# A change to a kernel

A Trainium2 kernel in raw Bass. Each change is traced through the code before it is run; then its result is given, and at the end why.

## The inputs

From the reference program:

~~~python
D_MODEL = 1024
BATCH = 1
SEQ = 256
DEPTH = 2
GRID_W = 64
CTX_LEN = 256
N_MIXERS = 2
HEAD_DIM = 64
NORM_EPS = 1e-6
ATTN_SCALE = HEAD_DIM ** -0.5
A_HEADS = 16
A_KV_HEADS = 4
A_GROUP = A_HEADS // A_KV_HEADS
A_WIDTH = A_HEADS * HEAD_DIM
A_KV_WIDTH = A_KV_HEADS * HEAD_DIM
A_IN = 2 * A_WIDTH + 2 * A_KV_WIDTH
ROPE_THETA = 10000.0
ROPE_AXIS_DIM = HEAD_DIM // 2
ROPE_HALF = ROPE_AXIS_DIM // 2
Q_BLOCK = 128
B_HEADS = 16
B_WIDTH = B_HEADS * HEAD_DIM
B_IN = 4 * B_WIDTH
WIN_R = 8
WIN_C = 16
N_A_LAYERS = (DEPTH + N_MIXERS - 1) // N_MIXERS
N_B_LAYERS = DEPTH // N_MIXERS
N_HEADS = 16
HEAD_DIM_2 = D_MODEL // N_HEADS
MOBA_BLOCK = 256
MOBA_TOPK = 3
N_BUCKETS = 32
MAX_DISTANCE = 128
D_FF = 2816
N_EXPERTS = 8
TOP_K = 2
D_FF_EXPERT = 3584
N_DENSE = (DEPTH + 1) // 2
N_MOE = DEPTH // 2
RMS_EPS = 1e-6
NEG_BIG = -1e30
_drawn_inputs = setup_inputs
def setup_inputs(seed=0):
    out = dict(first_inputs(seed))
    for name, value in second_inputs(seed + 1).items():
        if name != "x":
            out[name + "_2"] = value
    return out
def setup_inputs(seed=0):
    import zlib
    import numpy as np
    out = dict(_drawn_inputs(seed))
    spreads = {}
    factors = {'norm_g': 8.0,
     'a_q_norm_g': 4.456,
     'a_k_norm_g': 8.0,
     'b_rpb': 34.095,
     'final_norm_2': 7.937}
    for name, (base, spread) in spreads.items():
        noise = np.random.default_rng([zlib.crc32(name.encode()), seed]).standard_normal(out[name].shape)
        drawn = base * np.exp(spread * noise) if base else spread * noise
        out[name] = __import__('jax').numpy.asarray(drawn.astype(out[name].dtype))
    for name, factor in factors.items():
        out[name] = (out[name] * factor).astype(out[name].dtype)
    return out
~~~

## The kernel

This version passes the check below. Parts that the changes do not touch are left out, as marked.

~~~python
from contextlib import ExitStack
import numpy as np
import concourse.bass as bass
from concourse import mybir
ALU = mybir.AluOpType
ACT = mybir.ActivationFunctionType
AX = mybir.AxisListType
F32 = mybir.dt.float32
F32R = mybir.dt.float32r
I32 = mybir.dt.int32
U32 = mybir.dt.uint32
P = 128
D = 1024
CH = D // P
TOK = 256
TT = TOK // P
HEADS, HD = 16, 64
PAIRS = HEADS // 2
KVH = 4
GRID_W = 64
# ... lines 21 to 24 left out
EXP, FE = 8, 3584
# ... lines 26 to 32 left out
MAXOVER = 3
UV = 42
V_NORM, V_BMOD, V_MIX, V_FFN, V_C = 0, 16, 64, 80, 96
NVEC = 112
def shape_constants():
# ... lines 38 to 46 left out
    c0 = np.clip(col - 8, 0, GRID_W - 16)[:, None]
    kc = np.arange(GRID_W)[None, :]
    near = np.where((kc >= c0) & (kc < c0 + 16), 0.0, NEG)
    strict = (k < q).astype(f)
# ... lines 51 to 61 left out
K_ID, K_NEAR, K_STRICT, K_NEGS, K_CAUSAL, K_END = 0, 128, 192, 320, 448, 832
def build(nc, A, out, dbg=None, stop=None):
    scratch = nc.dram_tensor("t5_rows", [HEADS, T5W], F32, kind="Internal").ap()
# ... lines 65 to 69 left out
    units, at, unit_at = [], {}, {}
    def columns(name, w, blocks=None):
        at.setdefault(name, len(units))
        for cb in blocks or range(w.shape[1] // 512):
            for half in range(2):
                unit_at[name, cb, half] = len(units)
                rows, cols = slice(half * 512, half * 512 + 512), slice(cb * 512, cb * 512 + 512)
# ... lines 77 to 79 left out
    for cb in range(5):
# ... lines 81 to 105 left out
    blocks_of = {"a_in": [4] * 5, "a_out": [4] * 2, "b_in": [4] * 8, "b_out": [2] * 2, "qkv0": [4, 4, 4, 4, 2, 2],
                 "o0": [2] * 2, "qkv1": [4, 4, 4, 4, 2, 2], "o1": [2] * 2}
    group_engine, group_at = [], {}
# ... lines 109 to 111 left out
        group_at[name] = len(group_engine)
# ... lines 113 to 128 left out
        for cb, n in enumerate(blocks_of[name]):
# ... lines 130 to 137 left out
    last_unit = {k: unit_at[k, len(v) - 1, 1] for k, v in blocks_of.items()}
    last_unit["ff"] = ff_at[2, HF - 1]
    def emptied_by(g):
        return group_engine[g], group_engine[:g + 1].count(group_engine[g])
    top = ExitStack()
    with top:
        semaphores = {}
        def sem(name):
            if name not in semaphores:
                semaphores[name] = top.enter_context(nc.semaphore(name))
            return semaphores[name]
# ... lines 149 to 154 left out
        xs = sb("xs", [P, 2 * TT, D])
        ident = sb("ident", [P, K_END])
        near, strict = ident[:, K_NEAR:K_STRICT], ident[:, K_STRICT:K_NEGS]
        negstrict, causal = ident[:, K_NEGS:K_CAUSAL], ident[:, K_CAUSAL:K_END]
        eye = ident[:, 0:P]
        vec_t = sb("vec_t", [P, NVEC])
        ones = sb("ones", [P, TOK])
        stat = sb("stat", [P, 16])
# ... lines 163 to 173 left out
        h_lo = sb("h_lo", [P, CH, 2 * TOK], F32R, ahead)
        prob = sb("prob", [P, 3, 512], F32, ahead)
# ... lines 176 to 224 left out
        y_e = sb("y_e", [P, D])
# ... lines 226 to 249 left out
        visit_units += [(1, 0, 0), (1, 0, 1), (2, NJ - 1, 0), (2, NJ - 1, 1)]
        NV = len(visit_units)
        last_units = [u for u in visit_units if u[:2] != (1, 0)]
# ... lines 253 to 260 stand in the diff
        def unit_view(ring, n, a):
            return ring[:, n % NRAW, :].rearrange("p (a n) -> p a n", a=a)
        landed = [sem(f"weights_landed_{i}") for i in range(NRAW)]
        hi_ready, lo_ready, w_used = sem("w_hi_ready"), sem("w_lo_ready"), sem("w_used")
        x_landed = [sem(f"expert_weights_landed_{i}") for i in range(6)]
# ... lines 266 to 268 left out
        emptied = {"act": sem("bank_emptied_act"), "dve": sem("bank_emptied_dve")}
        def attention_plan():
# ... lines 271 to 279 left out
            plans["a"] = ua
            plans["b"] = [u for u in ua if u[2] < PAIRS]
            plans["s"] = [(h, [(0, 0, 0, P, 0), (1, P, 0, TOK, P)], h // 2) for h in range(HEADS)]
# ... lines 283 to 290 stand in the diff
        def key_operand(st, h, k0, n):
            par = h % 2 * HD
            if st == "a":
                return k_a[par:par + HD, h // 4, k0:k0 + n]
            return (k_b if st == "b" else k_2)[par:par + HD, h // 2, k0:k0 + n]
# ... lines 296 to 299 left out
        norm_tiles = {"n0": 4, "n1": 4, "f1": 2, "n2": 2, "n3": 2, "n4": 2, "n5": 2, "n6": 2}
        whole = ("n0", "n1", "n2", "n3", "n4")
        signals = {"squares": norm_tiles, "mean": {st: 1 for st in norm_tiles}, "root": {st: 1 for st in norm_tiles},
# ... lines 303 to 311 left out
        stage_sem = {role: sem(role) for role in signals}
        def reached(st, role, n):
            stages = list(signals[role])
            return stage_sem[role], sum(signals[role][s] for s in stages[:stages.index(st)]) + n
# ... lines 316 to 319 left out
        def softplus_slot(h):
            return softplus[:, h % 4, 0:T5W]
        def weight_slot(h):
            return stick[:, h % 4, 0:T5W]
# ... lines 324 to 338 left out
        def _(sp):
# ... lines 340 to 358 left out
            def load_t5_bias(heads):
                sp.wait_ge(sem("t5_rows_stored"), 16)
                for h in heads:
                    if h >= BIAS_RING:
                        sp.wait_ge(sem("m_bias_used"), h - BIAS_RING + 1)
                    for t, c0, n in ((0, 0, P), (1, P, TOK)):
                        src = bass.AP(scratch.tensor, h * T5W + P * (1 - t), [[1, P], [1, n]])
                        sp.dma_start(bias_t[:, h % BIAS_RING, c0:c0 + n], src).then_inc(sem(f"bias_landed_{h % BIAS_RING}"), 16)
# ... lines 367 to 373 stand in the diff
                    load_near_bias(range(BIAS_RING, HEADS))
                if n == at["o0"]:
                    sp.wait_ge(sem("f1_x_done"), 2)
                    load_t5_bias(range(BIAS_RING))
                if n == at["o1"] + 3:
                    load_t5_bias(range(BIAS_RING, HEADS))
                load_unit(n)
            if stop:
                sp.wait_ge(sem({"a": "a_x_done", "b": "b_x_done", "f": "bank_emptied_dve"}[stop]), {"a": 8, "b": 4, "f": x_done_in("o1")[1]}[stop])
                sp.dma_start(out[0].rearrange("(t p) d -> p t d", p=P), xs[:, 0:TT, :]).then_inc(sem("stored"), 16)
                sp.wait_ge(sem("stored"), 16)
                return
            def load_expert_unit(v, n, kind, j, half, e):
# ... lines 387 to 392 left out
                sp.dma_start(ring6(raw, raw_x, n, 4), src).then_inc(x_landed[n % 6], 16)
# ... lines 394 to 403 left out
            last_visit = sp.value_load(ids[0:1, 12:13], min_val=EXP - 1, max_val=EXP + MAXOVER - 1)
# ... lines 405 to 412 left out
            sp.dma_start(out[0].rearrange("(t p) d -> p t d", p=P), xs[:, TT:2 * TT, :]).then_inc(sem("stored"), 16)
            sp.wait_ge(sem("stored"), 16)
        @block.scalar
        def _(act):
# ... lines 417 to 420 left out
            rows = [(V_NORM, A["norm_g"].rearrange("l (c p) -> (l c) p", p=P)),
# ... lines 422 to 448 left out
            nc.scalar.activation(prob[0:HEADS, 0, 0:T5W], bank[7][0:HEADS, 0:T5W], ACT.Copy).then_inc(sem("t5_copied"), 1)
            act.wait_ge(sem("t5_copied"), 1)
            act.dma_start(scratch, prob[0:HEADS, 0, 0:T5W]).then_inc(sem("t5_rows_stored"), 16)
            act.wait_ge(sem("vec_t_ready"), 1)
            nc.scalar.activation(silu_c[:].rearrange("p c w -> p w c"),
                                 vec_t[:, V_C:V_C + 2 * CH].rearrange("p (w c) -> p w c", w=2),
# ... lines 455 to 463 left out
                nc.scalar.activation(mod_row_of(cb), mod_bank(l, cb)[0:4, :], ACT.Copy).then_inc(sem("mod_row_ready"), 1)
            for cb in range(6):
# ... lines 466 to 474 stand in the diff
                                         accum_out=stat[:, t:t + 1]).then_inc(stage_sem["squares"], 1)
                if read_before is not None:
                    wait_used(act, read_before)
                for c in range(CH):
                    act.wait_ge(*reached(st, "h_full", c + 1))
                    nc.scalar.activation(h_hi[:, c, 0:tiles * P], work[:, c % 2, 0:tiles * P], ACT.Copy).then_inc(stage_sem["h_hi"], 1)
            def linear(name, blocks, per_block, evac, after=None):
                g0 = group_at[name]
                for cb in range(blocks):
                    split(unit_at[name, cb, 1] + 3)
                    for i in range(per_block[cb]):
                        g = g0 + sum(per_block[:cb]) + i
                        act.wait_ge(product, g + 1)
                        evac(cb, i, bank[g % 4]).then_inc(emptied["act"], 1)
                    if after:
                        after(cb)
# ... lines 491 to 500 stand in the diff
                        if st != "s" and i >= 3:
                            act.wait_ge(*reached(st, "prob_turned", i - 2))
                        if st == "s":
                            a = softplus_slot(i)
                            act.wait_ge(*reached("s", "scores", i + 1))
# ... lines 506 to 515 stand in the diff
                                last = nc.scalar.activation(prob[:, i % 3, c0:c0 + nk], s[:, c0:c0 + nk], ACT.Exp,
# ... lines 517 to 522 stand in the diff
                        act.wait_ge(*reached(st, "prob_turned", u + 1))
                        if u >= 2:
                            act.wait_ge(*reached(st, "mixed", u - 1))
                        nc.scalar.activation(prob_t[:, u % 2, 0:w], bank[T_BANK[u % 2]][:, 0:w], ACT.Copy)\
                          .then_inc(stage_sem["prob_t"], 1)
                    u = i - SPLIT_LAG[st]
                    if u in ends:
# ... lines 530 to 536 stand in the diff
                    if j >= 3:
                        act.wait_ge(sem("a_qk_normed"), j - 2)
                    if cb < 2:
                        return nc.scalar.activation(prob[:, j % 3, :], b[:], ACT.Copy)
                    nc.scalar.activation(v_a[:, i, :], b[:, 256:512], ACT.Copy)
                    return nc.scalar.activation(prob[:, j % 3, 0:256], b[:, 0:256], ACT.Copy)
                return nc.scalar.activation(z_a[:, (cb - 3) * 4 + i, :], b[:], ACT.Silu)
            def turn_a(cb):
# ... lines 545 to 548 left out
                if 1 <= cb <= 3:
                    for tt in range(4):
# ... lines 551 to 553 left out
                        cols = slice(tt * P, (tt + 1) * P)
                        if cb - 1 < 2:
                            last = nc.scalar.activation(q_a[:, (cb - 1) * 4:cb * 4, cols], src, ACT.Copy, scale=HD ** -0.5)
                        else:
                            last = nc.scalar.activation(k_a[:, :, cols], src, ACT.Copy)
# ... lines 559 to 563 left out
            linear("a_in", 5, [4] * 5, evac_a, turn_a)
            attention("a")
            split(at["a_out"] + 4)
# ... lines 567 to 573 stand in the diff
                c = cb % 2 * 4 + i
                if cb < 2:
                    return nc.scalar.activation(q_b[:, c, :].rearrange("p (t n) -> p t n", t=TT), flipped(b),
# ... lines 577 to 582 left out
            linear("b_in", 8, [4] * 8, evac_b)
            attention("b")
            split(at["b_out"] + 4)
# ... lines 586 to 593 stand in the diff
                                     accum_out=stat[:, t:t + 1]).then_inc(stage_sem["squares"], 1)
            def evac_qkv(flip):
                def evac(cb, i, b):
# ... lines 597 to 599 left out
                        return nc.scalar.activation(q_2[:, c, :].rearrange("p (t n) -> p t n", t=TT), src,
                                                    ACT.Copy, scale=HD ** -0.5)
                    if cb < 4:
# ... lines 603 to 614 stand in the diff
                act.wait_ge(product, g0 + 2 * j + 1)
                if j >= 2:
                    act.wait_ge(emptied["dve"], emptied_by(g0 + 2 * j - 3)[1])
                nc.scalar.activation(hid_s[:, j % 2, :], bank[(g0 + 2 * j) % 4][:], ACT.Silu).then_inc(emptied["act"], 1)
                split(ff_at[3, j] + 3)
                act.wait_ge(emptied["dve"], emptied_by(g0 + 2 * j + 1)[1])
                if j >= 2:
                    wait_used(act, ff_at[2, j - 2])
# ... lines 623 to 646 stand in the diff
                for half in range(2):
                    act.wait_ge(sem("n5_turned"), 2 * t + half + 1)
                    nc.scalar.activation(y_e[:, half * 512:(half + 1) * 512], bank[6 + half][:], ACT.Copy).then_inc(sem("n5_turned_kept"), 1)
# ... lines 650 to 652 left out
            nc.scalar.activation(gates[:, :, 1], gates[:, :, 0], ACT.Exp).then_inc(sem("gap_exp"), 1)
# ... lines 654 to 666 left out
            last_visit = act.value_load(ids[0:1, 12:13], min_val=EXP - 1, max_val=EXP + MAXOVER - 1)
            def visit(v, last):
# ... lines 669 to 672 left out
                for n, kind, j, half in steps:
# ... lines 674 to 688 left out
                    if kind == 2 and j == NJ - 1:
                        act.wait_ge(x_split_free, v * NV + n + 7)
                        nc.scalar.activation(y_e[:, half * 512:(half + 1) * 512], bank[4 + half][:], ACT.Copy).then_inc(sem("y_ready"), 1)
                    if not last or n + 6 < NV:
                        round_unit(v, n + 6)
            with act.Fori(0, last_visit) as v:
# ... lines 695 to 702 stand in the diff
            last_count = {}
            def then(ins, name):
                last_count[name] = last_count.get(name, 0) + 1
                ins.then_inc(sem(name), 1)
                dve.wait_ge(sem(name), last_count[name])
            def split(upto):
                while state["split"] < min(upto, NS):
                    m = state["split"]
                    dve.wait_ge(hi_ready, m + 1)
                    nc.vector.tensor_tensor(w_lo[:, m % NSPLIT, :], raw[:, m % NRAW, :],
                                            w_hi[:, m % NSPLIT, :].bitcast(F32), ALU.subtract).then_inc(lo_ready, 1)
# ... lines 714 to 735 left out
            def add_mod_bias(l, cb):
                dve.wait_ge(sem("mod_turned"), 4 * l + cb + 1)
                b = vec_t[:, V_BMOD + 24 * l + 4 * cb:V_BMOD + 24 * l + 4 * cb + 4]
                nc.vector.tensor_tensor(mod[:, l, 4 * cb:4 * cb + 4, :], mod_bank(l, cb)[:, 0:8].rearrange("p (c w) -> p c w", w=2),
                                        b.unsqueeze(2).broadcast_to([P, 4, 2]), ALU.add).then_inc(sem("mod_ready"), 1)
# ... lines 741 to 753 left out
                dve.wait_ge(*reached(st, "squares", tiles))
# ... lines 755 to 758 left out
            def norm(st, tiles, scale, shift, read_before):
                r = roots(st, tiles)
                for t in range(tiles):
                    nc.vector.tensor_scalar(diag[:, t, :], eye, r[:, t:t + 1], None, ALU.mult).then_inc(stage_sem["diag"], 1)
                if read_before is not None:
                    wait_used(dve, read_before)
                width = tiles * P
                def rest(c):
                    dve.wait_ge(*reached(st, "h_hi", c + 1))
                    dve.wait_ge(*reached(st, "h_full", c + 1))
                    nc.vector.tensor_tensor(h_lo[:, c, 0:width], work[:, c % 2, 0:width],
                                            h_hi[:, c, 0:width].bitcast(F32), ALU.subtract).then_inc(stage_sem["h_lo"], 1)
                for c in range(CH):
                    dve.wait_ge(*reached(st, "transposed", c + 1))
                    if c >= 2:
                        dve.wait_ge(*reached(st, "h_lo", c - 1))
                    for w in range(tiles // TT):
                        cols = slice(w * TOK, (w + 1) * TOK)
                        if shift:
                            last = nc.vector.tensor_scalar(work[:, c % 2, cols], bank[4 + c % 4][:, cols], scale(c, w),
                                                           shift(c, w), ALU.mult, ALU.add)
                        else:
                            last = nc.vector.tensor_scalar(work[:, c % 2, cols], bank[4 + c % 4][:, cols], scale(c, w),
                                                           None, ALU.mult)
                    last.then_inc(stage_sem["h_full"], 1)
                    if c:
                        rest(c - 1)
                rest(CH - 1)
            def add_gates(n0, n1):
                for n in range(n0, n1):
                    dve.wait_ge(sem("gate_spread"), n + 1)
                    if n < 4:
                        dve.wait_ge(sem("gate_bias_landed"), 32)
                    else:
                        dve.wait_ge(sem("gate_bias_1_landed"), 16)
                    g = gate_b[:, n // 2 % 2, n % 2 * 512:(n % 2 + 1) * 512]
                    nc.vector.tensor_tensor(g, bank[4 + n % 4][:], g, ALU.add).then_inc(sem("gate_ready"), 1)
            def attention(st, gate, read_before):
# ... lines 797 to 799 left out
                def finish(i):
                    u = i - lag - 2
                    if u in ends:
                        p = ends[u]
                        dve.wait_ge(*reached(st, "mixed", u + 1))
                        if p >= 2:
                            dve.wait_ge(*reached(st, "out_hi", p - 1))
                            dve.wait_ge(*reached(st, "out_lo", p - 1))
# ... lines 808 to 813 left out
                        ins.then_inc(stage_sem["gated"], 1)
                    u = i - SPLIT_LAG[st] - 1
                    if u in ends:
# ... lines 817 to 819 left out
                        dve.wait_ge(*reached(st, "out_hi", p + 1))
                        dve.wait_ge(*reached(st, "gated", p + 1))
                        nc.vector.tensor_tensor(dst, work[:, 2 + p % 2, 0:TOK], hi.bitcast(F32), ALU.subtract)\
                          .then_inc(stage_sem["out_lo"], 1)
                for i in range(n + SPLIT_LAG[st] + 2):
                    if st == "s":
                        finish(i)
                    if i < n:
                        h, segs, _ = plan[i]
                        s = bank[S_BANK[st][i % len(S_BANK[st])]]
                        dve.wait_ge(*reached(st, "scores", i + 1))
                        if st == "s":
                            w = T5W
# ... lines 833 to 841 stand in the diff
                            ins = nc.vector.tensor_tensor_scan(o[:, w - 1:P - 1:-1], ones[:, 0:TOK], a[:, w - 1:P - 1:-1], 0.0,
# ... lines 843 to 852 stand in the diff
                                ins = nc.vector.tensor_tensor(s[:, 0:TOK], s[:, 0:TOK], near_bias(h)[:, segs[0][0], :], ALU.add)
                                ins.then_inc(sem("b_bias_used"), 1)
                                dve.wait_ge(sem("b_bias_used"), i + 1)
                            if st == "m":
                                dve.wait_ge(sem("m_bias_ready"), h + 1)
                                ins = nc.vector.tensor_tensor(s[:, 0:T5W], s[:, 0:T5W], bias_t[:, h % BIAS_RING, :], ALU.add)
                                ins.then_inc(sem("m_bias_used"), 1)
                                dve.wait_ge(sem("m_bias_used"), i + 1)
                            if i >= 4:
                                dve.wait_ge(*reached(st, "exp", i - 3))
                            for j, (t, q0, k0, nk, c0) in enumerate(segs):
                                last = nc.vector.tensor_reduce(negmax[:, i % 4, j:j + 1], s[:, c0:c0 + nk], AX.X, ALU.max, negate=True)
                            last.then_inc(stage_sem["negmax"], 1)
                    u = i - 1
                    if st != "s" and 0 <= u < n:
                        segs = plan[u][1]
                        dve.wait_ge(*reached(st, "exp", u + 1))
# ... lines 870 to 873 left out
                        last.then_inc(stage_sem["prob"], 1)
                    if st != "s":
                        finish(i)
            def residual(name, st, tiles, gates):
                g0 = group_at[name]
                for cb in range(2):
                    split(at[name] + 2 * cb + 4)
                    cols = slice(cb * 512, (cb + 1) * 512)
                    for t in range(tiles):
                        g = g0 + cb * tiles + t
                        dve.wait_ge(product, g + 1)
                        x = xs[:, t, cols]
                        if gates:
                            tmp = work[:, g % 2, :]
                            if g - g0 >= 2:
                                dve.wait_ge(sem(st + "_x_done"), g - g0 - 1)
                            ins = nc.vector.tensor_tensor(tmp, bank[g % 4][:], gate_b[:, gates(t), cols], ALU.mult)
                            ins.then_inc(emptied["dve"], 1)
                            dve.wait_ge(emptied["dve"], emptied_by(g)[1])
                            ins = nc.vector.tensor_tensor(x, x, tmp, ALU.add)
                        else:
                            ins = nc.vector.tensor_tensor(x, x, bank[g % 4][:], ALU.add)
                            ins.then_inc(emptied["dve"], 1)
# ... lines 897 to 905 stand in the diff
                    if cb == 3:
                        add_mod_bias(1, cb)
# ... lines 908 to 910 left out
                for tt in range(4):
                    j = 4 * cb + tt
                    sq, qn = prob_t[:, 0, 0:w], work[:, 0, 0:w]
                    src = prob[:, j % 3, 0:w]
                    dst = qk_slot(j)
                    dve.wait_ge(emptied["act"], group_at["a_in"] + j + 1)
# ... lines 917 to 922 left out
                    nc.vector.tensor_scalar(v, ss, 1.0 / HD, EPS, ALU.mult, ALU.add).then_inc(sem("a_qk_mean"), 1)
                    dve.wait_ge(sem("a_qk_root"), j + 1)
                    ins = nc.vector.tensor_tensor(per_head(qn), per_head(src), r.unsqueeze(2).broadcast_to([P, heads, HD]), ALU.mult)
# ... lines 926 to 931 left out
                    if tt < TT:
# ... lines 933 to 940 left out
                        for a in range(2):
                            for half in range(2):
                                ins = nc.vector.tensor_tensor(o5[:, :, a, half, :], q5[:, :, a, 1 - half, :],
                                                              sgn[:, a, half, :].unsqueeze(1).broadcast_to([P, heads, 16]), ALU.mult)
                        then(ins, "a_qk_rotated")
                        for o in outs:
                            ins = nc.vector.tensor_tensor(o, per_head(t1), per_head(t2), ALU.add)
                    else:
                        for o in outs:
                            ins = nc.vector.tensor_tensor(o, per_head(qn), qk_g[:, kind, :].unsqueeze(1).broadcast_to([P, heads, HD]), ALU.mult)
# ... lines 951 to 953 left out
            def gate_a(p, b, o):
                w = p // PAIRS
                return nc.vector.tensor_tensor(o, b[:, 0:TOK], z_a[:, p % PAIRS, w * TOK:(w + 1) * TOK], ALU.mult)
            dve.wait_ge(emptied["act"], group_at["a_out"])
            attention("a", gate_a, last_unit["a_in"])
            gains(1)
            dve.wait_ge(sem("gate_ready"), 4)
            residual("a_out", "a", 4, lambda t: t // TT)
# ... lines 962 to 970 stand in the diff
            dve.wait_ge(emptied["act"], emptied_by(group_at["b_in"] + 31)[1])
            attention("b", gate_bx, last_unit["b_in"])
            dve.wait_ge(sem("gate_ready"), 6)
            residual("b_out", "b", 2, lambda t: 0)
# ... lines 975 to 978 left out
            for t in range(TT):
                nc.vector.scalar_tensor_tensor(xs[:, t, :], xs[:, t, :], r[:, t:t + 1], gate_b[:, 1, :], ALU.mult, ALU.mult)\
                  .then_inc(sem("f1_x_done"), 1)
            dve.wait_ge(sem("f1_x_done"), 2)
# ... lines 983 to 988 left out
            g0 = group_at["ff"]
            for j in range(HF):
                split(ff_at[1, j] + 3)
                split(ff_at[3, j] + 3)
                dve.wait_ge(product, g0 + 2 * j + 2)
                dve.wait_ge(emptied["act"], emptied_by(g0 + 2 * j)[1])
# ... lines 995 to 997 left out
                nc.vector.tensor_tensor(hid_f[:, j % 2, :], hid_s[:, j % 2, :], bank[(g0 + 2 * j + 1) % 4][:], ALU.mult)\
                  .then_inc(emptied["dve"], 1)
                dve.wait_ge(emptied["dve"], emptied_by(g0 + 2 * j + 1)[1])
# ... lines 1001 to 1007 left out
            wait_used(dve, last_unit["ff"])
            for t in range(TT):
                for half in range(2):
                    x = xs[:, t, half * 512:(half + 1) * 512]
                    nc.vector.tensor_tensor(x, x, bank[4 + 2 * t + half][:], ALU.add).then_inc(sem("ff_x_done"), 1)
            dve.wait_ge(sem("ff_x_done"), 4)
# ... lines 1014 to 1032 left out
                dve.nop().then_inc(sem("x_added"), 1)
# ... lines 1034 to 1081 left out
            for i in range(MAXOVER):
                link(nc.vector.scalar_tensor_tensor(over_hot[:, i, :], over[:, 3, :], float(i), over[:, 1, :], ALU.is_equal, ALU.mult))
                for q in range(6):
                    ins = nc.vector.tensor_tensor(over_tmp[:, i, q, :], over_hot[:, i, :], facts[:, q, :], ALU.mult)
# ... lines 1086 to 1088 left out
            for i in range(MAXOVER):
                ins = nc.vector.tensor_tensor(over_tmp[:, i, 0, :], over_hot[:, i, :], count, ALU.mult)
# ... lines 1091 to 1107 left out
            def gathered(n):
                for b in range(2):
                    dve.wait_ge(sem("xe_hi_ready"), 2 * n + b - 1)
                    cols = slice(4 * b, 4 * b + 4)
# ... lines 1112 to 1119 left out
            last_visit = dve.value_load(ids[0:1, 12:13], min_val=EXP - 1, max_val=EXP + MAXOVER - 1)
# ... lines 1121 to 1141 left out
                    dve.wait_ge(sem("x_combined"), v * 4 + i + 1)
                    x = xs[:, i % 2, i // 2 * 512:(i // 2 + 1) * 512]
                    nc.vector.tensor_tensor(x, x, bank[(3, 6, 7, 2)[i]][:], ALU.add).then_inc(sem("x_added"), 1)
# ... lines 1145 to 1168 left out
            pool.wait_ge(sem("a_x_done"), 8)
# ... lines 1170 to 1195 left out
            pool.wait_ge(sem("f1_x_done"), 2)
# ... lines 1197 to 1203 left out
        def _(pe):
# ... lines 1205 to 1210 left out
            nc.tensor.transpose(bank[6][:, 0:NVEC], work[0:NVEC, 0, 0:P], eye[0:NVEC, 0:NVEC]).then_inc(sem("vec_turned"), 1)
# ... lines 1212 to 1245 left out
            def norm(st, tiles):
                pe.wait_ge(*reached(st, "diag", tiles))
                for c in range(CH):
                    if c >= 4:
                        pe.wait_ge(*reached(st, "h_lo", c - 3))
                    for t in range(tiles):
# ... lines 1252 to 1265 stand in the diff
                                who, n = emptied_by(g + i - 4)
                                pe.wait_ge(emptied[who], n)
                            b = bank[(g + i) % 4]
                            for c in range(4):
                                k = 4 * half + c
                                first_, last_ = half == 0 and c == 0, half == 1 and c == 3
                                if f[0] == "rows":
                                    cols = slice(f[1] * P, (f[1] + 1) * P)
                                    ins = three(b[:], h_hi[:, k, cols], h_lo[:, k, cols], hi[:, c, :], lo[:, c, :], first_, last_)
                                else:
                                    cols = slice(f[1] * P, (f[1] + 1) * P)
                                    ins = three(b[:, 0:f[2]], hi[:, c, cols], lo[:, c, cols], h_hi[:, k, 0:f[2]], h_lo[:, k, 0:f[2]],
                                                first_, last_)
                            if half:
                                ins.then_inc(product, 1)
                        if not half:
                            ins.then_inc(w_used, 1)
                    g += len(form)
                    if after:
                        after(cb)
            def attention(st):
                plan, lag = plans[st], LAG[st]
                starts, n = group_starts(st), len(plan)
                for i in range(n + lag + 1):
                    if i < n:
# ... lines 1291 to 1293 left out
                        if i >= ring:
                            if st == "s":
                                pe.wait_ge(sem("s_log_weight"), i - ring + 1)
                            else:
                                pe.wait_ge(*reached(st, "exp", i - ring + 1))
# ... lines 1299 to 1305 stand in the diff
                        pe.wait_ge(*reached(st, "prob", u + 1))
                        if u >= 2:
                            pe.wait_ge(*reached(st, "prob_t", u - 1))
                        w = sum(x[3] for x in plan[u][1])
                        source = weight_slot(u) if st == "s" else prob[:, u % 3, :]
                        for k in range(w // P):
                            last = nc.tensor.transpose(bank[T_BANK[u % 2]][:, k * P:(k + 1) * P], source[:, k * P:(k + 1) * P], eye)
                        last.then_inc(stage_sem["prob_turned"], 1)
                    u = i - lag - 1
                    if 0 <= u < n:
                        h, segs, p = plan[u]
                        par = h % 2 * HD
                        if u in starts and p >= 2:
                            pe.wait_ge(*reached(st, "gated", p - 1))
                        pe.wait_ge(*reached(st, "prob_t", u + 1))
                        b = bank[O_BANK[p % 2]]
                        for t, q0, k0, nk, c0 in segs:
                            for k in range(nk // P):
                                last = nc.tensor.matmul(b[par:par + HD, t * P:(t + 1) * P], value_operand(st, h, k0 // P + k),
                                                        prob_t[:, u % 2, c0 + k * P:c0 + (k + 1) * P],
                                                        start=(k == 0), stop=(k == nk // P - 1))
                        last.then_inc(stage_sem["mixed"], 1)
                pe.wait_ge(*reached(st, "out_lo", max(group_ends(st).values()) + 1))
            def spread_gates(w, n0):
                for half in range(2):
                    nc.tensor.matmul(bank[4 + (n0 + half) % 4][:], spread[:, w * P:(w + 1) * P], gate_row[:, half * 512:(half + 1) * 512],
                                     start=True, stop=True).then_inc(sem("gate_spread"), 1)
            rows = lambda n: [("rows", t) for t in range(n)]
# ... lines 1334 to 1339 stand in the diff
                turn_qk(cb)
                if cb < 4:
                    turn_mod(1, cb)
            def turn_qk(cb):
                if not 1 <= cb <= 3:
                    return
                for tt in range(4):
                    j = 4 * (cb - 1) + tt
                    pe.wait_ge(sem("a_qk_done"), j + 1)
                    if j >= 3:
                        pe.wait_ge(sem("a_qk_kept"), j - 2)
# ... lines 1351 to 1360 stand in the diff
            attention("a")
            linear("a_out", 2, lambda cb: rows(4))
# ... lines 1363 to 1377 stand in the diff
            norm("n3", 2)
            g0 = group_at["ff"]
# ... lines 1380 to 1392 left out
            for j in range(HF):
                for kind in (1, 3):
                    m = ff_at[kind, j]
                    g = g0 + 2 * j + (kind == 3)
                    pe.wait_ge(lo_ready, m + 1)
                    who, n = emptied_by(g - 4)
                    pe.wait_ge(emptied[who], n)
# ... lines 1400 to 1405 stand in the diff
                    ins.then_inc(product, 1)
                if j:
# ... lines 1408 to 1414 stand in the diff
            if done("f"):
                return
            pe.wait_ge(product, len(group_engine))
            pe.wait_ge(*x_done_in("o1"))
# ... lines 1419 to 1470 left out
            last_visit = pe.value_load(ids[0:1, 12:13], min_val=EXP - 1, max_val=EXP + MAXOVER - 1)
# ... lines 1472 to 1482 left out
                            pe.wait_ge(sem("x_added"), v * 4 + 4)
# ... lines 1484 to 1506 left out
                                     start=True, stop=True).then_inc(sem("x_combined"), 1)
# ... lines 1508 to 1515 left out
def kernel(**inputs):
# ... lines 1517 to 1521 left out
    A = {k: nc.dram_tensor("in_" + k, a.shape, mybir.dt.from_np(a.dtype), kind="ExternalInput").ap() for k, a in arrays.items()}
# ... lines 1523 to 1526 left out
~~~

## The check

Each version is built for the chip and then run in the instruction-level simulator with its race detector on. The run must end, and the outputs must be finite and agree with the reference within bounds. A version can fail by a data race, a semaphore race, a deadlock, NaN or inf, wrong values, a read of memory that it has not written, or a refusal by the build. The simulator fills memory that was never written with NaN and refuses most reads of bytes that still belong to an earlier tile.

## Change 1, to the kernel above

~~~diff
--- before.py
+++ after.py
@@ -253,8 +253,8 @@
         LEAD = 2
         def visit_steps(last):
             return [(LEAD + k, *u) for k, u in enumerate(last_units if last else visit_units)]
-        def x_done_in(name):
-            return emptied["dve"], emptied_by(group_at[name] + sum(blocks_of[name]) - 1)[1]
+        def x_done_in(name, t=TT - 1):
+            return emptied["dve"], emptied_by(group_at[name] + sum(blocks_of[name]) - 1)[1] - (TT - 1 - t)
         def wait_used(eng, m):
             name, n = used_by[m]
             eng.wait_ge(sem(name), n)
@@ -283,8 +283,8 @@
             plans["m"] = plans["s"]
             return plans
         plans = attention_plan()
-        LAG = {"a": 2, "b": 2, "s": 5, "m": 2}
-        SPLIT_LAG = {"a": 4, "b": 4, "s": 9, "m": 4}
+        LAG = {"a": 2, "b": 2, "s": 3, "m": 2}
+        SPLIT_LAG = {"a": 4, "b": 4, "s": 5, "m": 4}
         def query_operand(st, h, q0):
             par = h % 2 * HD
             return {"a": q_a, "b": q_b}.get(st, q_2)[par:par + HD, h // 2, q0:q0 + P]
@@ -367,7 +367,7 @@
             for n in range(NS):
                 if (done("a") and n == at["b_in"] + 2) or (done("b") and n == at["qkv0"] + 2):
                     break
-                if n == at["b_out"]:
+                if n == at["b_out"] + 2:
                     wait_used(sp, unit_at["b_in", 5, 1])
                     load_near_bias(range(BIAS_RING))
                 if n == at["b_out"] + 3:
@@ -466,9 +466,9 @@
                 split(at["mod0"] + 2 * cb + 4)
                 keep_mod_row(0, cb)
             def norm(st, tiles, x_done, read_before):
-                act.wait_ge(*x_done)
                 act.wait_ge(sem("t5_rows_stored"), 16)
                 for t in range(tiles):
+                    act.wait_ge(*x_done(t))
                     if t:
                         act.wait_ge(*reached(st, "squares", t))
                     nc.scalar.activation(prob[:, 0:2, :].rearrange("p a n -> p (a n)"), xs[:, t, :], ACT.Square,
@@ -491,10 +491,9 @@
             def attention(st):
                 plan, lag = plans[st], LAG[st]
                 ends, n = group_ends(st), len(plan)
+                if st == "s":
+                    nc.scalar.preload_act_table_set("natural_log_exp_and_others")
                 for i in range(n + SPLIT_LAG[st] + 1):
-                    if st == "s" and 4 <= i < n + 4:
-                        act.wait_ge(sem("s_log_weight"), i - 3)
-                        nc.scalar.activation(weight_slot(i - 4), weight_slot(i - 4), ACT.Exp).then_inc(stage_sem["prob"], 1)
                     if i < n:
                         h, segs, _ = plan[i]
                         s = bank[S_BANK[st][i % len(S_BANK[st])]]
@@ -506,10 +505,8 @@
                             nc.scalar.activation(a, s[:, 0:T5W], ACT.Abs).then_inc(sem("s_abs"), 1)
                             act.wait_ge(sem("s_abs"), i + 1)
                             nc.scalar.activation(a, a, ACT.Exp, scale=-1.0).then_inc(sem("s_exp_abs"), 1)
-                            if i % 4 == 3:
-                                for k in range(i - 3, i + 1):
-                                    act.wait_ge(sem("s_exp_abs"), k + 1)
-                                    nc.scalar.activation(softplus_slot(k), softplus_slot(k), ACT.Ln, bias=1.0).then_inc(sem("s_log1p"), 1)
+                            act.wait_ge(sem("s_exp_abs"), i + 1)
+                            nc.scalar.activation(a, a, ACT.Ln, bias=1.0).then_inc(sem("s_log1p"), 1)
                         else:
                             act.wait_ge(*reached(st, "negmax", i + 1))
                             for j, (t, q0, k0, nk, c0) in enumerate(segs):
@@ -517,6 +514,9 @@
                                                             bias=negmax[:, i % 4, j:j + 1],
                                                             accum_out=total[:, i % 4, j:j + 1])
                             last.then_inc(stage_sem["exp"], 1)
+                    if st == "s" and 1 <= i <= n:
+                        act.wait_ge(sem("s_log_weight"), i)
+                        nc.scalar.activation(weight_slot(i - 1), weight_slot(i - 1), ACT.Exp).then_inc(stage_sem["prob"], 1)
                     u = i - lag
                     if 0 <= u < n:
                         w = sum(x[3] for x in plan[u][1])
@@ -530,7 +530,7 @@
                         p = ends[u]
                         act.wait_ge(*reached(st, "gated", p + 1))
                         nc.scalar.activation(out_hi(p, h_hi), gated_slot(p), ACT.Copy).then_inc(stage_sem["out_hi"], 1)
-            norm("n0", 4, (sem("x_landed"), 32), None)
+            norm("n0", 4, lambda t: (sem("x_landed"), 32), None)
             def evac_a(cb, i, b):
                 if cb < 3:
                     j = 4 * cb + i
@@ -567,7 +567,7 @@
             split(at["b_in"] + 2)
             if done("a"):
                 return
-            norm("n1", 4, (sem("a_x_done"), 8), last_unit["a_out"])
+            norm("n1", 4, lambda t: (sem("a_x_done"), 5 + t), last_unit["a_out"])
             def flipped(b):
                 return b[:, 0:TOK].rearrange("p (t n) -> p t n", t=TT)[:, :, ::-1]
             def evac_b(cb, i, b):
@@ -586,8 +586,8 @@
             split(at["qkv0"] + 2)
             if done("b"):
                 return
-            act.wait_ge(sem("b_x_done"), 4)
             for t in range(TT):
+                act.wait_ge(sem("b_x_done"), 3 + t)
                 if t:
                     act.wait_ge(*reached("f1", "squares", t))
                 nc.scalar.activation(prob[:, 0:2, :].rearrange("p a n -> p (a n)"), xs[:, t, :], ACT.Square,
@@ -603,12 +603,12 @@
                         return nc.scalar.activation(k_2[:, c, :], b[:, 0:TOK], ACT.Copy)
                     return nc.scalar.activation(v_2[:, i, (cb - 4) * 512:(cb - 3) * 512], b[:], ACT.Copy)
                 return evac
-            norm("n2", 2, (sem("f1_x_done"), 2), last_unit["b_out"])
+            norm("n2", 2, lambda t: (sem("f1_x_done"), 1 + t), last_unit["b_out"])
             linear("qkv0", 6, [4, 4, 4, 4, 2, 2], evac_qkv(False))
             attention("s")
             split(at["o0"] + 4)
             split(at["ff"] + 2)
-            norm("n3", 2, x_done_in("o0"), last_unit["o0"])
+            norm("n3", 2, lambda t: x_done_in("o0", t), last_unit["o0"])
             g0 = group_at["ff"]
             for j in range(HF):
                 split(ff_at[1, j] + 3)
@@ -623,24 +623,24 @@
                 nc.scalar.activation(hid_hi[:, j % 2, :], hid_f[:, j % 2, :], ACT.Copy).then_inc(sem("ff_hid_hi"), 1)
                 split(ff_at[1, min(j + 1, HF - 1)] + 2)
             split(at["qkv1"] + 2)
-            norm("n4", 2, (sem("ff_x_done"), 4), last_unit["ff"])
+            norm("n4", 2, lambda t: (sem("ff_x_done"), 2 * t + 2), last_unit["ff"])
             linear("qkv1", 6, [4, 4, 4, 4, 2, 2], evac_qkv(True))
             split(NS - 1)
             attention("m")
             split(NS)
             if done("f"):
                 return
-            def squares(st, tiles):
+            def squares(st, tiles, x_done, scratch):
                 for t in range(tiles):
+                    act.wait_ge(*x_done(t))
                     if t:
                         act.wait_ge(*reached(st, "squares", t))
-                    nc.scalar.activation(y_e[:], xs[:, t, :], ACT.Square, accum_out=stat[:, t:t + 1]).then_inc(stage_sem["squares"], 1)
+                    nc.scalar.activation(scratch(t), xs[:, t, :], ACT.Square, accum_out=stat[:, t:t + 1]).then_inc(stage_sem["squares"], 1)
             def round_unit(v, n):
                 act.wait_ge(x_landed[n % 6], v * (16 * NV // 6) + 16 * (n // 6 + 1))
                 act.wait_ge(x_split_free, v * NV + n + 1)
                 nc.scalar.activation(ring6(w_hi, w_hi_x, n, 1)[:, 0, :], ring6(raw, raw_x, n, 1)[:, 0, :], ACT.Copy).then_inc(x_hi_ready, 1)
-            act.wait_ge(*x_done_in("o1"))
-            squares("n5", TT)
+            squares("n5", TT, lambda t: x_done_in("o1", t), lambda t: y_e[:])
             for n in range(3):
                 round_unit(0, n)
             for t in range(TT):
@@ -695,8 +695,7 @@
                 visit(v, False)
             with act.Fori(last_visit, last_visit + 1) as v:
                 visit(v, True)
-            act.wait_ge(sem("x_added"), last_visit * 4 + 8)
-            squares("n6", TT)
+            squares("n6", TT, lambda t: (sem("x_added"), last_visit * 4 + 7 + t), lambda t: xs[:, TT + t, :])
         @block.vector
         def _(dve):
             state = {"split": 0}
@@ -833,9 +832,6 @@
                             a, o = softplus_slot(i), weight_slot(i)
                             dve.wait_ge(sem("s_log1p"), i + 1)
                             then(nc.vector.scalar_tensor_tensor(a, s[:, 0:w], 0.0, a, ALU.max, ALU.add), "s_full_softplus")
-                            a3 = a.rearrange("p (b k) -> p b k", b=3)[:, ::2, :]
-                            then(nc.vector.tensor_tensor(a3, a3, strict.unsqueeze(1).broadcast_to([P, 2, P]), ALU.mult),
-                                 "s_past_softplus")
                             if i >= 4:
                                 dve.wait_ge(*reached("s", "prob_turned", i - 3))
                             nc.vector.tensor_tensor_scan(o[:, P - 1::-1], ones[:, 0:P], a[:, P - 1::-1], 0.0, ALU.mult, ALU.add)
@@ -843,10 +839,7 @@
                                                                ALU.mult, ALU.add)
                             ins.then_inc(sem("s_softplus"), 1)
                             dve.wait_ge(sem("s_softplus"), i + 1)
-                            then(nc.vector.tensor_tensor(o, s[:, 0:w], o, ALU.subtract), "s_unmasked")
-                            o3 = o.rearrange("p (b k) -> p b k", b=3)[:, ::2, :]
-                            nc.vector.tensor_tensor(o3, o3, negstrict.unsqueeze(1).broadcast_to([P, 2, P]), ALU.add)\
-                              .then_inc(sem("s_log_weight"), 1)
+                            nc.vector.tensor_tensor(o, s[:, 0:w], o, ALU.subtract).then_inc(sem("s_log_weight"), 1)
                         else:
                             if st == "b":
                                 dve.wait_ge(sem("b_bias_ready"), h + 1)
@@ -897,9 +890,10 @@
                             continue
                         ins.then_inc(sem(st + "_x_done"), 1)
             norm("n0", 4, lambda c, w: gain[:, 0, c, w:w + 1], lambda c, w: mod[:, 0, c, w:w + 1], None)
-            add_gates(0, 4)
             for cb in range(5):
                 split(unit_at["a_in", cb, 1] + 3)
+                if cb == 0:
+                    add_gates(0, 4)
                 ahead_to = unit_at["a_in", cb + 1, 1] + 1 if cb < 4 else at["a_out"] + 2
                 if cb >= 3:
                     split(ahead_to)
@@ -962,9 +956,10 @@
             if done("a"):
                 return
             norm("n1", 4, lambda c, w: gain[:, 1, c, w:w + 1], lambda c, w: mod[:, 1, c, w:w + 1], last_unit["a_out"])
-            add_gates(4, 6)
             for cb in range(8):
                 split(at["b_in"] + 2 * cb + 4)
+                if cb == 0:
+                    add_gates(4, 6)
             def gate_bx(p, b, o):
                 unflip = lambda ap: ap.rearrange("p (t n) -> p t n", t=TT)
                 return nc.vector.tensor_tensor(unflip(o), unflip(b[:, 0:TOK])[:, :, ::-1], unflip(z_b[:, p, :]), ALU.mult)
@@ -1252,14 +1247,16 @@
                         last = nc.tensor.matmul(bank[4 + c % 4][:, t * P:(t + 1) * P], xs[:, t, c * P:(c + 1) * P], diag[:, t, :],
                                                 start=True, stop=True)
                     last.then_inc(stage_sem["transposed"], 1)
-                pe.wait_ge(*reached(st, "h_lo", CH))
-            def linear(name, blocks, forms, after=None):
+                pe.wait_ge(*reached(st, "h_lo", CH // 2))
+            def linear(name, blocks, forms, after=None, st=None):
                 g = group_at[name]
                 for cb in range(blocks):
                     form = forms(cb)
                     for half in range(2):
                         m = unit_at[name, cb, half]
                         pe.wait_ge(lo_ready, m + 1)
+                        if st and cb == 0 and half:
+                            pe.wait_ge(*reached(st, "h_lo", CH))
                         hi, lo = unit_view(w_hi, m, 4), unit_view(w_lo, m, 4)
                         for i, f in enumerate(form):
                             if half == 0 and g + i >= 4:
@@ -1299,7 +1296,9 @@
                         b = bank[S_BANK[st][i % len(S_BANK[st])]]
                         for t, q0, k0, nk, c0 in segs:
                             last = nc.tensor.matmul(b[:, c0:c0 + nk], query_operand(st, h, q0),
-                                                    key_operand(st, h, k0, nk), start=True, stop=True)
+                                                    key_operand(st, h, k0, nk), start=True, stop=st != "s")
+                            if st == "s":
+                                last = nc.tensor.matmul(b[:, c0 + nk - P:c0 + nk], eye, negstrict, start=False, stop=True)
                         last.then_inc(stage_sem["scores"], 1)
                     u = i - lag
                     if 0 <= u < n:
@@ -1334,6 +1333,10 @@
             cols = lambda n: [("cols", i, n) for i in range(4)]
             norm("n0", 4)
             def turn_a(cb):
+                if cb == 0:
+                    spread_gates(0, 0)
+                    spread_gates(1, 2)
+                    pe.wait_ge(sem("gate_ready"), 4)
                 for c in mod_after[cb]:
                     for half in range(2):
                         mod_unit(1, c, half)
@@ -1351,10 +1354,7 @@
                     for k in range(4):
                         last = nc.tensor.transpose(bank[4 + j % 3][:, k * P:(k + 1) * P], qk_slot(j)[:, k * P:(k + 1) * P], eye)
                     last.then_inc(sem("a_qk_turned"), 1)
-            spread_gates(0, 0)
-            spread_gates(1, 2)
-            pe.wait_ge(sem("gate_ready"), 4)
-            linear("a_in", 5, lambda cb: rows(4) if cb < 3 else cols(2 * TOK), turn_a)
+            linear("a_in", 5, lambda cb: rows(4) if cb < 3 else cols(2 * TOK), turn_a, "n0")
             pe.wait_ge(sem("a_qk_kept"), 12)
             pe.wait_ge(sem("mod_row_ready"), 12)
             pe.wait_ge(emptied["act"], group_at["a_out"])
@@ -1363,15 +1363,15 @@
             if done("a"):
                 return
             norm("n1", 4)
-            spread_gates(0, 4)
-            linear("b_in", 8, lambda cb: cols(TOK) if cb < 2 or cb >= 6 else cols(2 * TOK) if cb < 4 else rows(4))
+            linear("b_in", 8, lambda cb: cols(TOK) if cb < 2 or cb >= 6 else cols(2 * TOK) if cb < 4 else rows(4),
+                   lambda cb: cb == 0 and spread_gates(0, 4), "n1")
             pe.wait_ge(emptied["act"], emptied_by(group_at["b_in"] + 31)[1])
             attention("b")
             linear("b_out", 2, lambda cb: rows(2))
             if done("b"):
                 return
             norm("n2", 2)
-            linear("qkv0", 6, lambda cb: cols(TOK) if cb < 4 else rows(2))
+            linear("qkv0", 6, lambda cb: cols(TOK) if cb < 4 else rows(2), None, "n2")
             pe.wait_ge(emptied["act"], emptied_by(group_at["qkv0"] + 19)[1])
             attention("s")
             linear("o0", 2, lambda cb: rows(2))
@@ -1400,6 +1400,8 @@
                     hi, lo = unit_view(w_hi, m, 8), unit_view(w_lo, m, 8)
                     for i in range(2):
                         for c in range(CH):
+                            if g == g0 and c == CH // 2:
+                                pe.wait_ge(*reached("n3", "h_lo", CH))
                             f = slice(i * P, (i + 1) * P)
                             ins = three(bank[g % 4][:, i * TOK:(i + 1) * TOK], hi[:, c, f], lo[:, c, f], h_hi[:, c, 0:TOK], h_lo[:, c, 0:TOK],
                                         c == 0, c == CH - 1)
@@ -1408,7 +1410,7 @@
                     ff_out(j - 1)
             ff_out(HF - 1)
             norm("n4", 2)
-            linear("qkv1", 6, lambda cb: cols(TOK) if cb < 4 else rows(2))
+            linear("qkv1", 6, lambda cb: cols(TOK) if cb < 4 else rows(2), None, "n4")
             pe.wait_ge(emptied["act"], emptied_by(group_at["qkv1"] + 19)[1])
             attention("m")
             linear("o1", 2, lambda cb: rows(2))
~~~

### Trace

1. Hunks in order.
- `x_done_in` gains `t` and subtracts `TT - 1 - t` from a count of `emptied["dve"]`.
- `LAG["s"]` goes 5→3 and `SPLIT_LAG["s"]` 9→5.
- SP issues the first near-bias load at `b_out + 2` instead of `b_out`.
- ACT norms wait per tile on x-done. This touches `prob`, `stat` and `xs`.
- ACT attention "s": a table preload is added, Ln runs per head, and the weight Exp runs one head behind.
- n0 to n4, f1, n5 and n6 get new wait values. n6 writes its squares to `xs[:, TT + t]`.
- DVE "s": both mask operations are removed, and `s_log_weight` moves to the subtraction.
- `add_gates` moves into cb 0 of a_in and b_in. `spread_gates` moves after cb 0.
- The PE norm waits for only 4 `h_lo`; the first linear waits for all 8 before half 1, and ff waits at c = 4.
- PE scores for "s" get an added `eye` × `negstrict` matmul.

2. Does the PE mask reach the right columns? The segments are (c0=0, nk=128) and (c0=128, nk=256). The slices `c0 + nk - P:c0 + nk` are 0:128 and 256:384, which are blocks 0 and 2, the same blocks as the old `[:, ::2, :]`. With `eye` stationary the product is eyeᵀ·negstrict = negstrict, row q by column k, 128×128 (columns 320:448 of `ident`). Both operands are in SBUF and the output in PSUM, 384 fp32 columns at most, inside one bank.

3. Does the second segment's `start=True` spoil segment 0? By the Trainium skill's PSUM page it clears bits and not data. Segment 0's sum is already finished, and segment 1's own bits are set by its first matmul, so `start=False` adds there. Columns 128:256 get no matmul with stop; the same page says `last_mm` has no observable effect on hardware. The added matmul uses the full array and shares row groups with the K=64 tile before it, and `scores` increments on the last instruction.

4. Are the values the same? The NEG definition is left out; the reference has -1e30. At a masked place s ≈ -1e30. Abs gives 1e30, Exp with scale -1 gives 0, Ln(0+1) gives about 0, and `max(s,0)+a` gives about 0, which is what multiplication by `strict` gave. The weight is then exp(-1e30 - sum) = 0. Everything stays finite.

5. Removed DVE waits: `s_past_softplus` and `s_unmasked`. The scan now reads `a` after `then(..., "s_full_softplus")`, which waits. The subtraction reads `o` after `dve.wait_ge(sem("s_softplus"), i + 1)`. Its increment is `s_log_weight`, and PE's reuse of the score bank waits for it, so the last read of `s` is covered.

6. Slot reuse in "s". Abs(i) writes softplus slot i%4, last read by scan i-4. The old head-of-iteration wait is gone. In iteration i-1 ACT waited `s_log_weight` ≥ i-1, so heads 0..i-2 are through; at i=4 that is 3, and head 0 is done. Weight slot i%4 is written by DVE after `prob_turned` ≥ i-3, so head i-4 has been transposed, and its Exp came before that. Exp on head i-1 waits for count i; at i=16 it covers head 15.

7. Deadlock with lags 3 and 5, at i=8. ACT: scores 9, Ln 8, `s_log_weight` 8 (DVE iteration 7), `prob_turned` 6 (head 5, PE iteration 8), `mixed` 4 (head 3, PE iteration 7), then for an end at u=3 `gated` from DVE `finish(8)`. PE iteration 8 transposes head 5, whose Exp was in ACT iteration 6, then mixes head 4, whose `prob_t` was in ACT iteration 7. DVE `finish(8)` needs `mixed` 4, from PE iteration 7. Its second part, u=2, needs an `out_hi` from ACT iteration 7. DVE's own `prob_turned` 5 is head 4, PE iteration 7. No dependency points forward.

8. Ends: the PE range is 20, so mixed u reaches 15. The ACT range is 22, so `out_hi` u reaches 16. The DVE range is 23, so u reaches 17 and 16. All 16 heads drain. At a pair start u=2p, PE iteration u+4 waits for pair p-2, gated in DVE iteration u+2.

9. Per-tile waits. `a_x_done` runs cb then t: tile t finishes at 5+t. `b_x_done`: 3+t. `ff_x_done` runs t then half: 2t+2. `o0` and `o1`: the last group is tile 1, the one before it tile 0, both DVE, so minus 1 is tile 0. All counts come from one engine. `x_added`: i=2 finishes tile 0 and i=3 tile 1. The four starting counts are implied by PE's `v * 4 + 4`, so totals are +7 and +8.

10. Does n2's early start clash with f1? After `f1_x_done` 1, ACT writes `stat[:, 0:1]` while DVE may still read `r[:, 1:2]`. Even if `r` lay in the same columns these differ, and tile 1 waits for 2. The f1 squares have finished, since DVE waited for them in computing `r`.

11. n6 scratch: at +7 PE may still read `y_e` for the last combination; the scratch is now `xs[:, 2]` and `xs[:, 3]`. Inside one visit, gathers should precede `x_combined`, but those lines are left out. The final DVE store needs the n6 squares first. For n5, `y_e` is written once tile 0 of o1 is done while PE may still multiply tile 1; whether `y_e` overlays an attention buffer cannot be read from the printed lines.

12. Half-ready norm. PE leaves with `h_lo` 4, and half 0 of cb 0 reads k=0..3 only. `if st and cb == 0 and half` waits for 8 before k=4. ff waits at `c == CH // 2` in group g0, before k=4 of i=0. The callers pass n0, n1, n2 and n4; n3 is the ff case. Linear output is in banks 0–3 and norm in 4–7, so DVE's remaining reads do not collide.

13. Gates. a_in: DVE splits cb 0's units first and then waits for `gate_spread`; PE needs only those units to reach `turn_a(0)`. ACT splits before its evacuation, so its wait on `a_qk_normed` is not in that chain. Units up to cb 0 half 1 are used before the spread, so split rings can advance. PE waits `gate_ready` 4 before mod units reuse the banks. b_in: spreads go to banks 4 and 5 after all of `h_lo`. DVE reads them before the split of unit b_in+4, whose `lo_ready` PE awaits in cb 2, so attention "b" comes later than the reads.

14. SP: near-bias loads now follow units b_out and b_out+1. ACT's `split(unit_at["b_in", 7, 1] + 3)` reaches b_out+1 before attention "b", so raw slots free without the bias. Attention then receives it.

15. Is the preload legal? `preload_act_table_set` names a set which, by the Trainium skill's ScalarE page, holds both exp and ln, and Abs too. The builder's method is not described, so this stays a small doubt.

16. Weighing: no certain fault appears. The riskiest new access is the accumulated mask in the score bank, closed by the `start=False` rule and the matching columns. Remaining doubts are the overlay of `y_e`, unseen readers of `xs[:, 2:4]`, and the preload call. The forecast is a pass.

Verdict before the run: it passes the check (chance of passing: 77 in 100).

### Result

The version passed the check.

## Why change 1 passed

A near version failed with a data race:

~~~text
RaceCondition: Single-core race (core 0)
WRITE(y_e) without proper synchronization with prior op READ(y_e) which is PE instruction #9893, but this WRITE is only synchronized with PE instructions through #9892.
Prior Instruction I-14244 :  PE Matmult out=[dt.float32@bank2_set:[[512, 128], [1, 512]]] in=[dt.float32@y_e_set+512:[[1024, 128], [1, 512]], dt.float32@pick_gt_set+128:[[256, 128], [1, 128]]] start_tensor_calc=True stop_tensor_calc=True tile_size=(128, 128) tile_position=(0, 0)  update:S[x_combined]++1
[cut]
~~~

From that version to this one:

~~~diff
--- before.py
+++ after.py
@@ -631,15 +631,15 @@
             if done("f"):
                 return
-            def squares(st, tiles, x_done):
+            def squares(st, tiles, x_done, scratch):
                 for t in range(tiles):
                     act.wait_ge(*x_done(t))
                     if t:
                         act.wait_ge(*reached(st, "squares", t))
-                    nc.scalar.activation(y_e[:], xs[:, t, :], ACT.Square, accum_out=stat[:, t:t + 1]).then_inc(stage_sem["squares"], 1)
+                    nc.scalar.activation(scratch(t), xs[:, t, :], ACT.Square, accum_out=stat[:, t:t + 1]).then_inc(stage_sem["squares"], 1)
             def round_unit(v, n):
                 act.wait_ge(x_landed[n % 6], v * (16 * NV // 6) + 16 * (n // 6 + 1))
                 act.wait_ge(x_split_free, v * NV + n + 1)
                 nc.scalar.activation(ring6(w_hi, w_hi_x, n, 1)[:, 0, :], ring6(raw, raw_x, n, 1)[:, 0, :], ACT.Copy).then_inc(x_hi_ready, 1)
-            squares("n5", TT, lambda t: x_done_in("o1", t))
+            squares("n5", TT, lambda t: x_done_in("o1", t), lambda t: y_e[:])
             for n in range(3):
                 round_unit(0, n)
@@ -696,5 +696,5 @@
             with act.Fori(last_visit, last_visit + 1) as v:
                 visit(v, True)
-            squares("n6", TT, lambda t: (sem("x_added"), last_visit * 4 + 7 + t))
+            squares("n6", TT, lambda t: (sem("x_added"), last_visit * 4 + 7 + t), lambda t: xs[:, TT + t, :])
         @block.vector
         def _(dve):
~~~

The most fragile place is the n6 squares, where one wait for all four `x_added` increments became one per tile. `lambda t: (sem("x_added"), last_visit * 4 + 7 + t)` lets tile 0 start after the third addition of the last visit. That is sound for reading `xs[:, 0, :]`: `x = xs[:, i % 2, ...]` finishes tile 0 at i = 2. It does not cover the combination for i = 3, which PE may still run.

The near version wrote its squares to `y_e[:]`. Its message names a PE Matmult reading `y_e_set+512` into bank2 and updating `x_combined`; bank 2 is entry i = 3 of `(3, 6, 7, 2)`. The write was synchronized only through PE instruction #9892, while the read is #9893.

Here `lambda t: xs[:, TT + t, :]` removes that write from `y_e`. Only the n5 call keeps `y_e[:]`. Other readers of `xs[:, 2:4]` stand in left-out lines; the detector's silence covers them for this run.

The mask stays right because `start=False` adds `negstrict` to columns 0:128 and 256:384, the blocks formerly masked on DVE. The deciding rule, that a write needs synchronization covering another engine's earlier read of the same bytes, comes from the message.

On a chip. No chip run of this version is shown, and a pass in the simulator leaves that open.

The trace in hindsight. The forecast was right. Step 11 decided it: "at +7 PE may still read `y_e` for the last combination; the scratch is now `xs[:, 2]` and `xs[:, 3]`", exactly the near version's race.

Step 7 is false in one place: "Its second part, u=2, needs an `out_hi` from ACT iteration 7". Pairs are `h // 2`, so a pair ends at an odd head and u = 2 ends none. Head 3 takes that part in DVE iteration 9 and needs the `out_hi` of ACT iteration 8. The conclusion, no forward dependency, stands. Step 1 also counts n0 among the stages with new wait values, but n0 still waits for `x_landed` at 32; only the form of its argument changed, and nothing later rests on it.

Step 11's gather order, its `y_e` overlay and step 15's preload rested on left-out lines or unstated builder behaviour. The pass settles them for this check: the builder takes the preload, and no race or wrong value appeared.

To carry over. When one wait on a total is split into per-tile waits, check the instruction's output buffer as well as its input: the old total may also have ordered another engine's last read of the scratch.
